# A change to a kernel

A Trainium2 kernel in raw Bass. Each change is traced through the code before it is run; then its result is given, and at the end why.

## The inputs

From the reference program:

~~~python
D_MODEL = 1024
BATCH = 1
SEQ = 256
DEPTH = 2
HY_WIDTH = 768
HY_EMB = 33
HY_FFN = 64
HY_FAST_DECAY_PCT = 0.3
HY_SLOW_DECAY_PCT = 1.5
HY_TARGET = 1e-2
HEAD_DIM = 64
ATT_GROUPS = ((128, 1), (512, 4), (2048, 16))
HEADS_PER_GROUP = 4
N_HEADS = HEADS_PER_GROUP * len(ATT_GROUPS)
ATT_WIDTH = N_HEADS * HEAD_DIM
ATT_OUT = HEADS_PER_GROUP * HEAD_DIM
ROPE_THETA = 10000.0
N_BRANCHES = 2
IN_SPLITS = (3 * HY_WIDTH, ATT_WIDTH, ATT_WIDTH, ATT_WIDTH, D_MODEL, D_MODEL)
IN_COLS = sum(IN_SPLITS)
N_EXPERTS = 16
N_GROUPS = 4
EXPERTS_PER_GROUP = N_EXPERTS // N_GROUPS
TOP_K = 2
D_EXPERT = 512
NORM_EPS = 1e-6
MASK_VALUE = -1e30
kernel_name = "hybrid_hyena_dilated_attn_grouped_moe_encoder"
_drawn_inputs = setup_inputs
def setup_inputs(seed: int = 0) -> dict:
    key = jax.random.key(seed)
    ks = iter(jax.random.split(key, 32))
    def nrm(shape, scale):
        return jax.random.normal(next(ks), shape, jnp.float32) * scale
    D, E, F = D_MODEL, N_EXPERTS, D_EXPERT
    C3 = 3 * HY_WIDTH
    return {
        "x": nrm((BATCH, SEQ, D), 1.0),
        "c": nrm((BATCH, D), 1.0),
        "norm1_g": 1.0 + nrm((DEPTH, D), 0.02),
        "norm2_g": 1.0 + nrm((DEPTH, D), 0.02),
        "w_ada": nrm((DEPTH, D, 6 * D), D ** -0.5),
        "b_ada": nrm((DEPTH, 6 * D), 0.02),
        "w_in": nrm((DEPTH, D, IN_COLS), D ** -0.5),
        "w_sc": nrm((DEPTH, 3, C3), 3 ** -0.5),
        "b_sc": nrm((DEPTH, C3), 0.02),
        "hf_w1": nrm((DEPTH, HY_EMB, HY_FFN), HY_EMB ** -0.5),
        "hf_b1": nrm((DEPTH, HY_FFN), 0.1),
        "hf_w2": nrm((DEPTH, HY_FFN, HY_FFN), HY_FFN ** -0.5),
        "hf_b2": nrm((DEPTH, HY_FFN), 0.1),
        "hf_w3": nrm((DEPTH, HY_FFN, HY_FFN), HY_FFN ** -0.5),
        "hf_b3": nrm((DEPTH, HY_FFN), 0.1),
        "hf_w4": nrm((DEPTH, HY_FFN, 2 * HY_WIDTH), 0.01),
        "hf_freq": 1.0 + nrm((DEPTH, HY_FFN), 0.01),
        "hy_bias": nrm((DEPTH, HY_WIDTH), 0.5),
        "w_br_h": nrm((DEPTH, HY_WIDTH, D), HY_WIDTH ** -0.5),
        "w_br_a": nrm((DEPTH, ATT_OUT, D), ATT_OUT ** -0.5),
        "w_out": nrm((DEPTH, D, D), D ** -0.5),
        "router_w": nrm((D, E), D ** -0.5),
        "router_bias": nrm((E,), 0.01),
        "moe_w1": nrm((DEPTH, E, D, F), D ** -0.5),
        "moe_w3": nrm((DEPTH, E, D, F), D ** -0.5),
        "moe_w2": nrm((DEPTH, E, F, D), F ** -0.5),
        "final_g": 1.0 + nrm((D,), 0.02),
    }
def setup_inputs(seed=0):
    import zlib
    import numpy as np
    out = dict(_drawn_inputs(seed))
    spreads = {}
    factors = {'hf_freq': 8.0, 'final_g': 2.796}
    for name, (base, spread) in spreads.items():
        noise = np.random.default_rng([zlib.crc32(name.encode()), seed]).standard_normal(out[name].shape)
        drawn = base * np.exp(spread * noise) if base else spread * noise
        out[name] = __import__('jax').numpy.asarray(drawn.astype(out[name].dtype))
    for name, factor in factors.items():
        out[name] = (out[name] * factor).astype(out[name].dtype)
    return out
~~~

## The kernel

This version passes the check below. Parts that the changes do not touch are left out, as marked.

~~~python
from contextlib import ExitStack
import numpy as np
import concourse.bass as bass
from concourse import mybir
F32 = mybir.dt.float32
I32 = mybir.dt.int32
ALU = mybir.AluOpType
ACT = mybir.ActivationFunctionType
AX = mybir.AxisListType
P = 128
D = 1024
SEQ = 256
DEPTH = 2
NT = SEQ // P
ND = D // P
HY = 768
NH_CH = HY // P
NSC = 3 * NH_CH
EMB = 33
FFN = 64
HD = 64
HALF = HD // 2
GROUPS = 3
HPG = 4
HEADS = GROUPS * HPG
# ... lines 26 to 31 stand in the diff
FE = 512
NF = FE // P
EPS = 1e-6
NEG = -1e30
STEPS = NE // 2
FIRST = (0, NE - 1)
CAP_FIRST = 64
# ... lines 39 to 42 left out
W = 512
HW2 = HY // 2
SCALE = HD ** -0.5
N_ADA = 6 * D // W
# ... lines 47 to 56 left out
C_ID = 0
C_CT = C_ID + P
C_ST = C_CT + NT * SEQ
C_IC = C_ST + NT * SEQ
C_IS = C_IC + NT * SEQ
# ... lines 62 to 68 stand in the diff
C_STEP = C_DESC + NE
C_SORTED = C_STEP + STEPS
C_BASE = C_SORTED + NE
C_CAP = C_BASE + NE
C_ALL = C_CAP + NE
R_N1 = 0
R_WSC = R_N1 + ND
R_BSC = R_WSC + 3 * NSC
# ... lines 77 to 85 left out
def constants():
    f64 = np.float64
    tab = np.zeros((P, C_ALL), f64)
    tab[:, C_ID:C_ID + P] = np.eye(P)
    tok = np.arange(SEQ)
# ... lines 91 to 96 left out
    for t in range(NT):
        rows = slice(t * P, (t + 1) * P)
# ... lines 99 to 101 left out
        tab[:, C_IS + t * SEQ:C_IS + (t + 1) * SEQ] = (sin * wt).T[rows] / (2 * SEQ)
    f32 = np.float32
    inv = f32(10000.0) ** (-np.arange(HALF, dtype=f32) / f32(HALF))
    ang = (tok.astype(f32)[None, :] * inv[:, None]).astype(f64)
# ... lines 106 to 118 stand in the diff
    tab[:, C_DESC:C_DESC + NE] = NE - np.arange(NE)
    tab[:, C_STEP:C_STEP + STEPS] = P * np.arange(STEPS) + 1
    tab[:, C_SORTED:C_SORTED + NE] = 1.0
    tab[:, C_BASE:C_BASE + NE] = 1.0
# ... lines 123 to 137 left out
def trunk_kernel(nc, t, out):
    with ExitStack() as ctx:
        def sb(name, shape, dt=F32):
            return ctx.enter_context(nc.sbuf_tensor(name, shape, dt))
        def sem(name):
            return ctx.enter_context(nc.semaphore(name))
        ring = [sb(f"ring{r}", [P, 8 * W]) for r in range(RING)]
        cst = sb("cst", [P, C_ALL])
        x = sb("x", [P, NT, D])
        xn = sb("xn", [P, NT, D])
        hT = sb("hT", [P, ND, SEQ])
        g1b = sb("g1b", [P, D])
        g2b = sb("g2b", [P, D])
        hy = sb("hy", [P, 5 * HY + 2 * NH_CH * SEQ])
        Kr = hy[:, 0:2 * HY].rearrange("p (m c) -> p m c", m=2)
        Ks = hy[:, 2 * HY:4 * HY].rearrange("p (m c) -> p m c", m=2)
        KX = hy[:, 4 * HY:5 * HY]
        x0T = hy[:, 5 * HY:5 * HY + NH_CH * SEQ].rearrange("p (c n) -> p c n", c=NH_CH)
        zvT = hy[:, 5 * HY + NH_CH * SEQ:5 * HY + 2 * NH_CH * SEQ].rearrange("p (c n) -> p c n", c=NH_CH)
# ... lines 157 to 175 left out
        rs = sb("rs", [P, NT])
        eps = sb("eps", [P, 1])
# ... lines 178 to 183 stand in the diff
        area = sb("area", [P, AREA])
        cut = [0]
        def region(size):
            a = area[:, cut[0]:cut[0] + size]
            cut[0] += size
            assert cut[0] <= AREA, cut[0]
            return a
        decay = region(2 * NT * HY).rearrange("p (b t c) -> p b t c", b=2, t=NT)
        fu = region(SEQ)
        fk = region(SEQ)
# ... lines 194 to 219 stand in the diff
        sel = region(NT * P).rearrange("p (t s) -> p t s", t=NT)
        selg = [region(NT * P).rearrange("p (t s) -> p t s", t=NT) for _ in range(2)]
# ... lines 222 to 231 left out
        score, biased, pair, tA, tB, oh1, oh2, oh, tC, tD, gate_, pos_, tE = range(13)
# ... lines 233 to 241 left out
        where = region(STEPS * 2 * NT).rearrange("p (s j) -> p s j", s=STEPS)
# ... lines 243 to 248 left out
        bank = [ctx.enter_context(nc.psum_tensor(f"bank{i}", [P, 512], F32)) for i in range(8)]
        ident = cst[:, C_ID:C_ID + P]
        ctab = cst[:, C_CT:C_CT + NT * SEQ].rearrange("p (t f) -> p t f", t=NT)
        stab = cst[:, C_ST:C_ST + NT * SEQ].rearrange("p (t f) -> p t f", t=NT)
        ictab = cst[:, C_IC:C_IC + NT * SEQ].rearrange("p (t f) -> p t f", t=NT)
        istab = cst[:, C_IS:C_IS + NT * SEQ].rearrange("p (t f) -> p t f", t=NT)
        rcos = cst[:, C_COS:C_COS + SEQ]
        rsin = cst[:, C_SIN:C_SIN + 2 * SEQ]
        tri = cst[:, C_TRI:C_TRI + P]
        ones = cst[:, C_ONE:C_ONE + P]
        iota = cst[:, C_IOTA:C_IOTA + P]
        desc = cst[:, C_DESC:C_DESC + NE]
        step0 = cst[:, C_STEP:C_STEP + STEPS]
# ... lines 262 to 270 stand in the diff
        s_small = sem("s_small")
        s_filter = sem("s_filter")
# ... lines 273 to 284 left out
        v_mod = sem("v_mod")
        v_A1 = sem("v_A1")
        v_A2 = sem("v_A2")
# ... lines 288 to 294 left out
        v_kx = sem("v_kx")
        a_sq = sem("a_sq")
        v_xn = sem("v_xn")
        p_tr = sem("p_tr")
# ... lines 299 to 301 left out
        v_u = sem("v_u")
        p_qk = sem("p_qk")
# ... lines 304 to 321 stand in the diff
        p_z = sem("p_z")
        v_z = sem("v_z")
        p_y = sem("p_y")
        v_y = sem("v_y")
        p_gate = sem("p_gate")
        a_gate = sem("a_gate")
        p_br = sem("p_br")
        v_br = sem("v_br")
# ... lines 330 to 378 left out
        def settle(eng):
            eng.sem_inc(s_settled, 1)
        block = ctx.enter_context(nc.Block())
        @block.sync
        def _(sp):
            for L in range(DEPTH):
# ... lines 385 to 391 stand in the diff
                used |= {("out", n): (p_wo, L * 4 + 2 * n + 2) for n in range(2)}
                for n, (kind, b) in enumerate(stream):
# ... lines 394 to 443 left out
        def _(pool):
            for L in range(DEPTH):
# ... lines 446 to 463 left out
                for dst, src in loads:
                    pool.dma_start(dst, src).then_inc(s_small, 16)
                pool.wait_ge(slot_in[0], (L * PER_SLOT + 1) * 16)
                pool.wait_ge(v_layer, L + 1)
                settle(pool)
                pool.dma_start(decay, t["decay"]).then_inc(s_filter, 16)
                pool.dma_start(hw4, t["hf_w4"][L, :, :]).then_inc(s_filter, 16)
# ... lines 471 to 479 stand in the diff
        def _(pe):
            def mm(dst, lhsT, rhs, start, stop):
                return pe.matmul(dst, lhsT, rhs, start=start, stop=stop, skip_group_check=True)
            pe.wait_ge(s_start, 16 * N_START)
            pe.transpose(bank[0][:, 0:ND], crow, ident[0:ND, 0:ND]).then_inc(p_c, 1)
            pe.wait_ge(v_c, 2)
            for L in range(DEPTH):
# ... lines 487 to 489 left out
                def block_of(kind, b):
                    return landed(at_[kind, b])[:, :].rearrange("p (k f) -> p k f", f=W)
# ... lines 492 to 495 left out
                pe.transpose(bank[6][0:FFN, 2 * P:2 * P + 4], hrow[:, :], ident[0:4, 0:4]).then_inc(p_vec, 1)
                def ada_post(n):
                    pe.wait_ge(v_ada, L * N_ADA + n + 1)
                    if n // 2 in (2, 5):
                        q = (n // 2 == 5) * 2 + n % 2
                        if q >= 1:
                            pe.wait_ge(v_mod, L * 4 + q)
                        mm(bank[7][:, :], ones, acc[:, n % 2, :], True, True).then_inc(p_mod, 1)
                    elif n // 2 in (3, 4):
                        half = slice(n % 2 * 64, n % 2 * 64 + 64)
                        for k in range(ND):
                            last = mm(bank[6][half, (n // 2) * ND + k:(n // 2) * ND + k + 1], acc[:, n % 2, k::ND],
                                      ones[:, 0:1], True, True)
                        last.then_inc(p_mod, 1)
                    else:
                        for j in range(4):
                            last = mm(bank[6][:, n * 4 + j:n * 4 + j + 1], acc[:, n % 2, j * P:(j + 1) * P],
                                      ones[:, 0:1], True, True)
                        last.then_inc(p_mod, 1)
# ... lines 515 to 574 left out
                for c in range(NSC):
                    w = block_of("in", c // 4)
                    if c >= 2:
                        pe.wait_ge(v_u, L * NSC + c - 1)
# ... lines 579 to 584 left out
                    if c % 2 and c >= 3:
                        ada(ada_after(c))
                        if c > 3:
                            ada_post(ada_after(c) - 1)
                    for u in taps_after(c):
                        taps(u)
                    for u in spectra_after(c):
# ... lines 592 to 598 stand in the diff
                    if g >= 2:
                        pe.wait_ge(v_qk, L * 6 + g - 1)
                    for xx in range(2):
                        for k in range(ND):
                            for hh in range(HPG):
                                a = o + hh * HD + xx * HALF
# ... lines 605 to 709 stand in the diff
                            pe.wait_ge(v_br, L * 8 + 2 * q + tt - 1)
                        for k in range(ks):
# ... lines 712 to 725 stand in the diff
                    if k % 4 == 0:
                        pe.wait_ge(v_br, L * 8 + 6 + k // 2)
                    for tt in range(NT):
                        last = pe.transpose(bank[4 + k // 2][:, (k % 2) * SEQ + tt * P:(k % 2) * SEQ + (tt + 1) * P],
                                            merged[:, tt, k * P:(k + 1) * P], ident)
                    if k % 2:
                        last.then_inc(p_mt, 1)
                for n in range(2):
                    w = block_of("out", n)
# ... lines 735 to 754 left out
                mm(bank[5][:, 2 * NE:3 * NE], ones, rb[oh][:, 1, :], False, True).then_inc(p_pos, 1)
# ... lines 756 to 873 left out
        def _(sc):
# ... lines 875 to 886 left out
            sc.activation(stat[:, 0, 0:ND], bank[0][:, 0:ND], ACT.Sigmoid).then_inc(a_c, 1)
            sc.wait_ge(s_start, 16 * N_START)
            for L in range(DEPTH):
                def squares(q):
# ... lines 891 to 897 left out
                    sc.activation(rs[:, :], ss[:, :], ACT.Sqrt, bias=eps[:, :]).then_inc(a_sq, 1)
# ... lines 899 to 903 left out
                for c in range(NSC):
                    sc.wait_ge(p_u, L * NSC + c + 1)
                    if c >= 2 * NH_CH + 1:
                        sc.wait_ge(v_u, L * NSC + c)
                    dst = x0T[:, c, :] if c < NH_CH else zvT[:, c - NH_CH, :] if c < 2 * NH_CH else tmp[:, 0:SEQ]
                    sc.activation(dst, bank[c % 2][:, 0:SEQ], ACT.Identity,
                                  bias=vT[:, R_BSC + c:R_BSC + c + 1],
                                  scale=vT[:, R_WSC + NSC + c:R_WSC + NSC + c + 1]).then_inc(a_u, 1)
                    for u in spectra_after(c):
                        b, m, n = u // 4, u // 2 % 2, u % 2
                        sc.wait_ge(p_ks, L * 9 + u + 1)
                        sc.activation((Kr, Ks)[b][:, m, n * HW2:(n + 1) * HW2], bank[2 + n][:, 0:HW2], ACT.Copy)\
# ... lines 916 to 951 stand in the diff
                      .then_inc(a_mt, 1)
                squares(1)
                sc.wait_ge(p_lg, L + 1)
                sc.activation(rt[score], bank[4][:, 0:NT * NE], ACT.Sigmoid).then_inc(a_lg, 1)
                def rows_to_h():
                    for k in range(4):
                        last = sc.activation(hg[:, k, :], bank[2][:, k * P:(k + 1) * P], ACT.Identity,
                                             bias=modT[:, 3 * ND + k:3 * ND + k + 1], scale=A2[:, k:k + 1])
# ... lines 960 to 962 left out
                for s in range(STEPS):
# ... lines 964 to 970 left out
                    sc.activation(selT, bank[1][:, 0:SEQ], ACT.Copy).then_inc(a_selT, 1)
# ... lines 972 to 1018 left out
        def _(dv):
# ... lines 1020 to 1033 left out
            def link(ins):
                count[0] += 1
                ins.then_inc(v_chain, 1)
                dv.wait_ge(v_chain, count[0])
            for L in range(DEPTH):
# ... lines 1039 to 1117 left out
                for c in range(NSC):
                    dv.wait_ge(a_u, L * NSC + c + 1)
# ... lines 1120 to 1130 left out
                    last.then_inc(v_u, 1)
# ... lines 1132 to 1142 left out
                dv.wait_ge(p_mod, (L + 1) * N_ADA)
                cols = slice(3 * ND, 5 * ND)
                link(dv.tensor_tensor(modT[:, cols], bank[6][:, cols], b2[:, :, :].rearrange("p a k -> p (a k)"), ALU.add))
                dv.scalar_tensor_tensor(A2[:, :], modT[:, 4 * ND:5 * ND], 1.0, n2[:, :],
# ... lines 1147 to 1247 stand in the diff
                        dv.wait_ge(p_br, L * 8 + 2 * q + tt + 1)
                        cols = slice((q % 2) * W, (q % 2 + 1) * W)
                        if q < 2:
                            dv.tensor_tensor(merged[:, tt, cols], bank[2 + tt][:, :], sg[:, q % 2, tt, :], ALU.mult)\
                              .then_inc(v_br, 1)
                        else:
                            link(dv.tensor_tensor(mtmp, bank[2 + tt][:, :], sg[:, q % 2, tt, :], ALU.mult))
                            dv.tensor_tensor(merged[:, tt, cols], merged[:, tt, cols], mtmp, ALU.add).then_inc(v_br, 1)
                            dv.wait_ge(v_br, L * 8 + 2 * q + tt + 1)
# ... lines 1257 to 1476 left out
~~~

## The check

Each version is built for the chip and then run in the instruction-level simulator with its race detector on. The run must end, and the outputs must be finite and agree with the reference within bounds. A version can fail by a data race, a semaphore race, a deadlock, NaN or inf, wrong values, a read of memory that it has not written, or a refusal by the build. The simulator fills memory that was never written with NaN and refuses most reads of bytes that still belong to an earlier tile.

## Change 1, to the kernel above

~~~diff
--- before.py
+++ after.py
@@ -26,6 +26,10 @@
 GW = HPG * HD
 RADIUS = 64
 DILATION = (1, 4, 16)
+CLASSES = DILATION[1]
+CLASS = SEQ // CLASSES
+KEYS = SEQ + 2 * CLASS
+UNITS = NT * HPG
 NE = 16
 NG = 4
 EPG = NE // NG
@@ -62,7 +66,7 @@
 C_COS = C_IS + NT * SEQ
 C_SIN = C_COS + SEQ
 C_MASK = C_SIN + 2 * SEQ
-C_TRI = C_MASK + (NT + 2) * SEQ
+C_TRI = C_MASK + NT * KEYS
 C_ONE = C_TRI + P
 C_IOTA = C_ONE + P
 C_DESC = C_IOTA + P
@@ -106,13 +110,13 @@
     tab[:, C_COS:C_COS + SEQ] = np.tile(np.cos(ang), (P // HALF, 1))
     tab[:, C_SIN:C_SIN + SEQ] = -np.tile(np.sin(ang), (P // HALF, 1))
     tab[:, C_SIN + SEQ:C_SIN + 2 * SEQ] = np.tile(np.sin(ang), (P // HALF, 1))
+    row, j = np.arange(P) % CLASS, np.arange(CLASS)
     for t in range(NT):
-        q = t * P + np.arange(P)
-        tab[:, C_MASK + t * SEQ:C_MASK + (t + 1) * SEQ] = np.where(np.abs(q[:, None] - tok[None, :]) <= RADIUS, 0, NEG)
-    for n, dil in enumerate(DILATION[1:]):
-        q = np.arange(P)
-        c = C_MASK + (NT + n) * SEQ
-        tab[:, c:c + SEQ] = np.where((q[:, None] - tok[None, :]) % dil == 0, 0, NEG)
+        c = C_MASK + t * KEYS
+        q = CLASSES * row + 2 * t + np.arange(P) // CLASS
+        tab[:, c:c + SEQ] = np.where(np.abs(q[:, None] - tok[None, :]) <= RADIUS, 0, NEG)
+        near = (row[:, None] - j[None, :]) % (DILATION[2] // CLASSES) == 0
+        tab[:, c + SEQ + CLASS:c + KEYS] = np.where(near, 0, NEG)
     tab[:, C_TRI:C_TRI + P] = np.triu(np.ones((P, P)), 1)
     tab[:, C_ONE:C_ONE + P] = 1.0
     tab[:, C_IOTA:C_IOTA + P] = np.arange(P)
@@ -178,6 +182,7 @@
         stat = sb("stat", [P, 12, 32])
         crow = stat[0:ND, 8:12, :].rearrange("k a b -> k (a b)")
         yatT = sb("yatT", [P, 2, SEQ])
+        prob = hy[:, 0:UNITS * KEYS].rearrange("p (u n) -> p u n", u=UNITS)
         order_i = sb("order_i", [P, NE], I32)
         over_i = sb("over_i", [P, 1], I32)
         AREA = 6656
@@ -194,26 +199,22 @@
         fh = region(SEQ)
         zpos = yatT[:, 0, :]
         hw4 = region(2 * HY)[0:FFN, :]
+        tmp = region(SEQ)
+        acc = region(2 * W).rearrange("p (b n) -> p b n", b=2)
         cut[0] = 0
         qr = region(GROUPS * 2 * SEQ).rearrange("p (g x n) -> p g x n", g=GROUPS, x=2)
         kr = region(GROUPS * 2 * SEQ).rearrange("p (g x n) -> p g x n", g=GROUPS, x=2)
-        vv = region(NT * HY).rearrange("p (t n) -> p t n", t=NT)
-        qm = xn[:, :, :].rearrange("p t d -> p (t d)").rearrange("p (x h n) -> p x h n", x=2, h=HPG)
-        sm_0 = region(2 * SEQ).rearrange("p (t n) -> p t n", t=NT)
-        tmp = region(2 * SEQ)
-        sm = [sm_0, tmp.rearrange("p (t n) -> p t n", t=NT)]
-        acc = area[:, cut[0]:cut[0] + 2 * W].rearrange("p (b n) -> p b n", b=2)
-        pT = region(2 * SEQ).rearrange("p (t n) -> p t n", t=NT)
-        yat = region(NT * GW).rearrange("p (t n) -> p t n", t=NT)
-        cut[0] = 0
-        ztok = region(NT * HY).rearrange("p (t c) -> p t c", t=NT)
-        Yr = region(2 * HY).rearrange("p (m c) -> p m c", m=2)
-        Ys = region(2 * HY).rearrange("p (m c) -> p m c", m=2)
+        v0 = region(NT * GW).rearrange("p (t n) -> p t n", t=NT)
+        v12 = region(CLASSES * GW).rearrange("p (r n) -> p r n", r=CLASSES)
+        turned = v12[:, 0:2, :].rearrange("p r n -> p (r n)").rearrange("p (x n) -> p x n", x=2)
+        crossed = v12[:, 2:4, :].rearrange("p r n -> p (r n)").rearrange("p (x n) -> p x n", x=2)
         ct = [region(HW2) for _ in range(4)]
+        pT = region(KEYS)
+        ztok = xn[:, :, :].rearrange("p t d -> p (t d)")[:, 0:NT * HY].rearrange("p (t c) -> p t c", t=NT)
+        sg = xn[:, :, :].rearrange("p t d -> p (t d)").rearrange("p (b t n) -> p b t n", b=2, t=NT)
         cut[0] = 0
         merged = region(NT * D).rearrange("p (t d) -> p t d", t=NT)
         mT = xn[:, :, :].rearrange("p t d -> p (t d)").rearrange("p (k n) -> p k n", k=ND)
-        sg = region(2 * NT * W).rearrange("p (b t n) -> p b t n", b=2, t=NT)
         mtmp = region(W)
         cut[0] = 0
         hg = hT[:, :, 0:P]
@@ -262,9 +263,7 @@
         is_sorted = cst[:, C_SORTED:C_SORTED + NE]
         base0 = cst[:, C_BASE:C_BASE + NE]
         cap0 = cst[:, C_CAP:C_CAP + NE]
-        def mask(g, qt):
-            c = C_MASK + (qt if g == 0 else NT + g - 1) * SEQ
-            return cst[:, c:c + SEQ]
+        mask = cst[:, C_MASK:C_MASK + NT * KEYS].rearrange("p (t n) -> p t n", t=NT)
         slot_in = [sem(f"slot_in{r}") for r in range(RING)]
         p_ada = sem("p_ada")
         s_start = sem("s_start")
@@ -304,18 +303,13 @@
         v_qk = sem("v_qk")
         p_v = sem("p_v")
         a_v = sem("a_v")
-        g_qm = sem("g_qm")
-        v_qm = sem("v_qm")
         p_s = sem("p_s")
         v_s = sem("v_s")
         a_p = sem("a_p")
+        v_p = sem("v_p")
         p_pt = sem("p_pt")
         a_pt = sem("a_pt")
         p_o = sem("p_o")
-        v_md = sem("v_md")
-        a_me = sem("a_me")
-        v_yat = sem("v_yat")
-        p_yat = sem("p_yat")
         a_yat = sem("a_yat")
         p_zt = sem("p_zt")
         a_zt = sem("a_zt")
@@ -385,7 +379,7 @@
                 used = {("ada", b): (p_ada, L * N_ADA + b + 1) for b in range(N_ADA)}
                 used |= {("in", b): (p_u, L * NSC + 4 * b + 4) for b in range(4)}
                 used |= {("in", 4): (p_qk, L * 6 + 1), ("in", 5): (p_qk, L * 6 + 3), ("in", 6): (p_qk, L * 6 + 5),
-                         ("in", 7): (p_v, L * 4 + 3), ("in", 8): (p_v, L * 4 + 4)}
+                         ("in", 7): (p_v, L * 3 + 1), ("in", 8): (p_v, L * 3 + 3)}
                 used |= {("in", IN_A + q): (p_gate, L * 8 + 2 * q + 2) for q in range(4)}
                 used |= {("brh", q): (p_br, L * 8 + 2 * q + 2) for q in range(2)}
                 used |= {("bra", 0): (p_br, L * 8 + 8)}
@@ -471,9 +465,6 @@
                 for n, g in ((2, g1b), (5, g2b)):
                     pool.dma_start(g[:, :], t["b_ada"][L, n * D:(n + 1) * D].rearrange("(a n) -> a n", a=1)
                                    .to_broadcast([P, D])).then_inc(s_gbias, 16)
-                pool.wait_ge(p_tr, L * 8 + 4)
-                settle(pool)
-                pool.memset(qm, 0.0).then_inc(g_qm, 1)
                 pool.wait_ge(p_br, (L + 1) * 8)
             pool.wait_ge(s_out, 16 * NT)
         @block.tensor
@@ -592,7 +583,7 @@
                         spectrum(u)
                     if c == C_NYQ:
                         nyquist()
-                for g in range(2 * GROUPS):
+                def project(g):
                     col = NSC * P + g * GW
                     b, o = col // W, col % W
                     w = block_of("in", b)
@@ -605,105 +596,130 @@
                                 last = mm(bank[4 + g % 2][hh * HALF:(hh + 1) * HALF, xx * SEQ:(xx + 1) * SEQ],
                                           w[:, k, a:a + HALF], hT[:, k, :], k == 0, k == ND - 1)
                     last.then_inc(p_qk, 1)
-                    if g == 0:
-                        ada_post(N_ADA - 1)
-                pe.wait_ge(v_mod, (L + 1) * 4)
-                pe.wait_ge(v_A2, L + 1)
-                for tt in range(NT):
-                    for half in range(2):
-                        b, o, n = (7, GW, GW) if half == 0 else (8, 0, W)
-                        w = block_of("in", b)
-                        for k in range(ND):
-                            last = mm(bank[6 + half][:, 0:n], hT[:, k, tt * P:(tt + 1) * P], w[:, k, o:o + n],
-                                      k == 0, k == ND - 1)
-                        last.then_inc(p_v, 1)
-                    if tt == 0:
-                        pe.wait_ge(a_v, L * 4 + 2)
-                pe.wait_ge(v_kx, (L + 1) * 2)
-                pe.wait_ge(v_u, (L + 1) * NSC)
-                pe.wait_ge(v_qk, (L + 1) * 6)
-                pe.wait_ge(a_v, (L + 1) * 4)
-                def scores(h):
-                    g = h // HPG
-                    pe.wait_ge(v_qm, L * GROUPS + g + 1)
-                    if h >= 2:
-                        pe.wait_ge(v_s, L * HEADS + h - 1)
-                    for qt in range(NT):
-                        for xx in range(2):
-                            last = mm(bank[h % 2][:, qt * SEQ:(qt + 1) * SEQ], qm[:, xx, h % HPG, qt * P:(qt + 1) * P],
-                                      kr[:, g, xx, :], xx == 0, xx == 1)
-                    last.then_inc(p_s, 1)
-                def attend(h):
-                    pe.wait_ge(a_p, L * HEADS + h + 1)
-                    if h >= 2:
-                        pe.wait_ge(a_pt, L * HEADS + h - 1)
-                    for qt in range(NT):
-                        for kt in range(NT):
-                            last = pe.transpose(bank[2 + h % 2][:, kt * SEQ + qt * P:kt * SEQ + (qt + 1) * P],
-                                                sm[h % 2][:, qt, kt * P:(kt + 1) * P], ident)
-                    last.then_inc(p_pt, 1)
-                def values(h):
-                    pe.wait_ge(a_pt, L * HEADS + h + 1)
-                    for qt in range(NT):
-                        for kt in range(NT):
-                            last = mm(bank[4 + 2 * qt + h // 8][:, (h % 8) * HD:(h % 8 + 1) * HD],
-                                      pT[:, kt, qt * P:(qt + 1) * P], vv[:, kt, h * HD:(h + 1) * HD],
-                                      kt == 0, kt == NT - 1)
-                    last.then_inc(p_o, 1)
-                scores(0)
-                for h in range(HEADS):
-                    if h + 1 < HEADS:
-                        scores(h + 1)
-                    if h:
-                        values(h - 1)
-                    attend(h)
-                values(HEADS - 1)
-                pe.wait_ge(v_yat, L + 1)
-                for c in range(2):
-                    for tt in range(NT):
-                        last = pe.transpose(bank[0][:, c * SEQ + tt * P:c * SEQ + (tt + 1) * P],
-                                            yat[:, tt, c * P:(c + 1) * P], ident)
-                last.then_inc(p_yat, 1)
-                for tt in range(NT):
-                    for half in range(2):
-                        for j in range(3):
-                            c = half * 3 + j
-                            last = pe.transpose(bank[1 + tt * 2 + half][:, j * P:(j + 1) * P],
-                                                zvT[:, c, tt * P:(tt + 1) * P], ident)
-                        last.then_inc(p_zt, 1)
-                pe.wait_ge(a_zt, (L + 1) * 4)
-                u = 0
-                for m in range(2):
-                    for n in range(2):
-                        if u >= 2:
-                            pe.wait_ge(v_z, L * 4 + u - 1)
-                        if u == 0:
-                            pe.wait_ge(a_yat, L + 1)
-                        for s, tab in enumerate((ctab, stab)):
-                            for tt in range(NT):
-                                last = mm(bank[2 * (u % 2) + s][:, 0:HW2], tab[:, tt, m * P:(m + 1) * P],
-                                          ztok[:, tt, n * HW2:(n + 1) * HW2], tt == 0, tt == NT - 1)
-                        last.then_inc(p_z, 1)
-                        u += 1
-                pe.wait_ge(v_z, (L + 1) * 4)
-                for c in range(NH_CH):
+                def conv_turn():
+                    pe.wait_ge(v_kx, (L + 1) * 2)
+                    pe.wait_ge(v_u, (L + 1) * NSC)
+                    for tt in range(NT):
+                        for half in range(2):
+                            for j in range(3):
+                                c = half * 3 + j
+                                last = pe.transpose(bank[tt * 2 + half][:, j * P:(j + 1) * P],
+                                                    zvT[:, c, tt * P:(tt + 1) * P], ident)
+                            last.then_inc(p_zt, 1)
+                def conv_spectrum(u):
+                    m, n = u // 2, u % 2
+                    if u == 0:
+                        pe.wait_ge(a_zt, (L + 1) * 4)
+                    if u >= 2:
+                        pe.wait_ge(v_z, L * 4 + u - 1)
+                    for s, tab in enumerate((ctab, stab)):
+                        for tt in range(NT):
+                            last = mm(bank[2 * (u % 2) + s][:, 0:HW2], tab[:, tt, m * P:(m + 1) * P],
+                                      ztok[:, tt, n * HW2:(n + 1) * HW2], tt == 0, tt == NT - 1)
+                    last.then_inc(p_z, 1)
+                def conv_back(c):
+                    if c == 0:
+                        pe.wait_ge(v_z, (L + 1) * 4)
                     if c >= 4:
                         pe.wait_ge(v_y, L * NH_CH + c - 3)
                     q = 0
-                    for spec, tab in ((Yr, ictab), (Ys, istab)):
+                    for spec, tab in ((Kr, ictab), (Ks, istab)):
                         for m in range(2):
-                            last = mm(bank[4 + c % 4][:, 0:SEQ], spec[:, m, c * P:(c + 1) * P], tab[:, m, :],
+                            last = mm(bank[c % 4][:, 0:SEQ], spec[:, m, c * P:(c + 1) * P], tab[:, m, :],
                                       q == 0, q == 3)
                             q += 1
                     last.then_inc(p_y, 1)
-                def gate(q):
+                project(0)
+                ada_post(N_ADA - 1)
+                conv_turn()
+                project(1)
+                conv_spectrum(0)
+                conv_spectrum(1)
+                project(2)
+                conv_spectrum(2)
+                conv_spectrum(3)
+                project(3)
+                for c in range(4):
+                    conv_back(c)
+                project(4)
+                for c in range(4, NH_CH):
+                    conv_back(c)
+                project(5)
+                def near_values():
+                    w = block_of("in", 7)
+                    for tt in range(NT):
+                        for k in range(ND):
+                            last = mm(bank[6][:, tt * GW:(tt + 1) * GW], hT[:, k, tt * P:(tt + 1) * P], w[:, k, GW:W],
+                                      k == 0, k == ND - 1)
+                    last.then_inc(p_v, 1)
+                def class_values(pair):
+                    w = block_of("in", 8)
+                    for r in range(2 * pair, 2 * pair + 2):
+                        for k in range(ND):
+                            for g in range(2):
+                                last = mm(bank[(7, 4)[pair]][g * CLASS:(g + 1) * CLASS, r % 2 * GW:(r % 2 + 1) * GW],
+                                          hT[:, k, :].rearrange("p (j r) -> p r j", r=CLASSES)[:, r, :],
+                                          w[:, k, g * GW:(g + 1) * GW], k == 0, k == ND - 1)
+                    last.then_inc(p_v, 1)
+                def scores(tt):
+                    if tt:
+                        pe.wait_ge(v_s, L * NT + tt)
+                    for xx in range(2):
+                        for hh in range(HPG):
+                            rows = slice(hh * HALF, (hh + 1) * HALF)
+                            mm(bank[hh][:, 0:SEQ], qr[rows, 0, xx, tt * P:(tt + 1) * P], kr[rows, 0, xx, :],
+                               xx == 0, xx == 1)
+                    for c in range(2):
+                        part = slice((2 * tt + c) * CLASS, (2 * tt + c + 1) * CLASS)
+                        for g in (1, 2):
+                            for xx in range(2):
+                                for hh in range(HPG):
+                                    rows = slice(hh * HALF, (hh + 1) * HALF)
+                                    last = mm(bank[hh][c * CLASS:(c + 1) * CLASS, SEQ + (g - 1) * CLASS:SEQ + g * CLASS],
+                                              qr[rows, g, xx, part], kr[rows, g, xx, part], xx == 0, xx == 1)
+                                    if (c, g, xx) == (1, 2, 1):
+                                        last.then_inc(p_s, 1)
+                def turn_prob(u):
+                    pe.wait_ge(v_p, L * UNITS + u + 1)
+                    if u:
+                        pe.wait_ge(a_pt, L * UNITS + u)
+                    for b in range(KEYS // P):
+                        last = pe.transpose(bank[5][:, b * P:(b + 1) * P], prob[:, u, b * P:(b + 1) * P], ident)
+                    last.then_inc(p_pt, 1)
+                def values(u):
+                    tt, hh = u // HPG, u % HPG
+                    pe.wait_ge(a_pt, L * UNITS + u + 1)
+                    rows, cols = slice(hh % 2 * HD, hh % 2 * HD + HD), slice(hh * HD, (hh + 1) * HD)
+                    o = hh // 2 * SEQ + tt * P
+                    for kt in range(NT):
+                        mm(bank[6][rows, o:o + P], v0[:, kt, cols], pT[:, kt * P:(kt + 1) * P], kt == 0, False)
+                    for c in range(2):
+                        last = mm(bank[6][rows, o + c * CLASS:o + (c + 1) * CLASS], v12[:, 2 * tt + c, cols],
+                                  pT[:, SEQ + c * CLASS:SEQ + (c + 1) * CLASS], False, True)
+                    last.then_inc(p_o, 1)
+                def gate(q, tt, half):
                     w = block_of("in", IN_A + q)
-                    for tt in range(NT):
-                        if q >= 1:
-                            pe.wait_ge(a_gate, L * 8 + 2 * q + tt - 1)
-                        for k in range(ND):
-                            last = mm(bank[tt][:, :], hT[:, k, tt * P:(tt + 1) * P], w[:, k, :], k == 0, k == ND - 1)
+                    if q >= 1 and half == 0:
+                        pe.wait_ge(a_gate, L * 8 + 2 * q + tt - 1)
+                    for k in range(4 * half, 4 * half + 4):
+                        last = mm(bank[(7, 4)[tt]][:, :], hT[:, k, tt * P:(tt + 1) * P], w[:, k, :],
+                                  k == 0, k == ND - 1)
+                    if half:
                         last.then_inc(p_gate, 1)
+                pe.wait_ge(v_mod, (L + 1) * 4)
+                pe.wait_ge(v_A2, L + 1)
+                near_values()
+                pe.wait_ge(v_qk, (L + 1) * 6)
+                pe.wait_ge(v_y, (L + 1) * NH_CH)
+                scores(0)
+                class_values(0)
+                scores(1)
+                class_values(1)
+                pe.wait_ge(a_v, (L + 1) * 3)
+                for u in range(UNITS):
+                    turn_prob(u)
+                    gate(u // 4, u // 2 % 2, u % 2)
+                    values(u)
                 def branch(q, w, src, ks, o):
                     for tt in range(NT):
                         if q >= 1:
@@ -712,14 +728,15 @@
                             last = mm(bank[2 + tt][:, :], src[:, k, tt * P:(tt + 1) * P], w[:, k, o:o + W],
                                       k == 0, k == ks - 1)
                         last.then_inc(p_br, 1)
-                pe.wait_ge(v_y, (L + 1) * NH_CH)
                 for q in range(2):
-                    gate(q)
                     wv = landed(at_["brh", q])[:, 0:NH_CH * W].rearrange("p (k f) -> p k f", f=W)
                     branch(q, wv, x0T, NH_CH, 0)
-                gate(2)
-                gate(3)
+                for q in (2, 3):
+                    for tt in range(NT):
+                        gate(q, tt, 0)
+                        gate(q, tt, 1)
                 wv = landed(at_["bra", 0])[:, 0:2 * D].rearrange("p (k f) -> p k f", f=D)
+                pe.wait_ge(a_yat, L + 1)
                 branch(2, wv, yatT, 2, 0)
                 branch(3, wv, yatT, 2, W)
                 for k in range(ND):
@@ -916,36 +933,45 @@
                           .then_inc(a_ks, 1)
                 for tt in range(NT):
                     for half in range(2):
-                        sc.wait_ge(p_v, L * 4 + 2 * tt + half + 1)
-                        o, n = (0, GW) if half == 0 else (GW, W)
-                        sc.activation(vv[:, tt, o:o + n], bank[6 + half][:, 0:n], ACT.Copy).then_inc(a_v, 1)
-                for h in range(HEADS):
-                    sc.wait_ge(v_s, L * HEADS + h + 1)
-                    for qt in range(NT):
-                        last = sc.activation(sm[h % 2][:, qt, :], sm[h % 2][:, qt, :], ACT.Exp,
-                                             bias=stat[:, 2, h * NT + qt:h * NT + qt + 1], scale=SCALE,
-                                             accum_out=stat[:, 1, h * NT + qt:h * NT + qt + 1])
-                    last.then_inc(a_p, 1)
-                    sc.wait_ge(p_pt, L * HEADS + h + 1)
-                    if h >= 1:
-                        sc.wait_ge(p_o, L * HEADS + h)
-                    sc.activation(pT[:, :, :].rearrange("p t n -> p (t n)"), bank[2 + h % 2][:, :], ACT.Copy)\
-                      .then_inc(a_pt, 1)
-                sc.wait_ge(v_md, L + 1)
-                sc.activation(stat[:, 4, 0:HEADS * NT], stat[:, 3, 0:HEADS * NT], ACT.Exp, scale=SCALE).then_inc(a_me, 1)
-                sc.wait_ge(p_yat, L + 1)
-                sc.activation(yatT[:, :, :].rearrange("p c n -> p (c n)"), bank[0][:, :], ACT.Copy).then_inc(a_yat, 1)
-                for tt in range(NT):
-                    for half in range(2):
                         sc.wait_ge(p_zt, L * 4 + 2 * tt + half + 1)
                         sc.activation(ztok[:, tt, half * HW2:(half + 1) * HW2],
-                                      bank[1 + tt * 2 + half][:, 0:HW2], ACT.Copy).then_inc(a_zt, 1)
-                for q in range(4):
+                                      bank[tt * 2 + half][:, 0:HW2], ACT.Copy).then_inc(a_zt, 1)
+                def weigh(tt):
+                    sc.wait_ge(v_s, L * NT + tt + 1)
+                    for u in range(tt * HPG, (tt + 1) * HPG):
+                        last = sc.activation(prob[:, u, :], prob[:, u, :], ACT.Exp, bias=stat[:, 2, u:u + 1],
+                                             scale=SCALE, accum_out=stat[:, 1, u:u + 1])
+                    last.then_inc(a_p, 1)
+                def keep_values(n, dst, src):
+                    sc.wait_ge(p_v, L * 3 + n + 1)
+                    sc.activation(dst.rearrange("p a n -> p (a n)"), src[:, :], ACT.Copy).then_inc(a_v, 1)
+                def open_gate(q, tt):
                     if q >= 2:
-                        sc.wait_ge(v_br, L * 8 + 2 * (q - 1))
-                    for tt in range(NT):
-                        sc.wait_ge(p_gate, L * 8 + 2 * q + tt + 1)
-                        sc.activation(sg[:, q % 2, tt, :], bank[tt][:, :], ACT.Sigmoid).then_inc(a_gate, 1)
+                        sc.wait_ge(v_br, L * 8 + 2 * (q - 2) + tt + 1)
+                    sc.wait_ge(p_gate, L * 8 + 2 * q + tt + 1)
+                    sc.activation(sg[:, q % 2, tt, :], bank[(7, 4)[tt]][:, :], ACT.Sigmoid).then_inc(a_gate, 1)
+                sc.wait_ge(v_qk, (L + 1) * 6)
+                keep_values(0, v0, bank[6])
+                weigh(0)
+                keep_values(1, v12[:, 0:2, :], bank[7])
+                weigh(1)
+                keep_values(2, v12[:, 2:4, :], bank[4])
+                for u in range(UNITS):
+                    sc.wait_ge(p_pt, L * UNITS + u + 1)
+                    if u:
+                        sc.wait_ge(p_o, L * UNITS + u)
+                    sc.activation(pT, bank[5][:, 0:KEYS], ACT.Copy).then_inc(a_pt, 1)
+                    if u % 2:
+                        open_gate(u // 4, u // 2 % 2)
+                sc.wait_ge(p_o, (L + 1) * UNITS)
+                for c in range(2):
+                    last = sc.activation(yatT[:, c, :].rearrange("p (j r) -> p r j", r=CLASSES),
+                                         bank[6][:, c * SEQ:(c + 1) * SEQ].rearrange("p (r j) -> p r j", r=CLASSES),
+                                         ACT.Copy)
+                last.then_inc(a_yat, 1)
+                for q in (2, 3):
+                    for tt in range(NT):
+                        open_gate(q, tt)
                 for j in range(4):
                     sc.wait_ge(p_mt, L * 4 + j + 1)
                     sc.activation(mT[:, 2 * j:2 * j + 2, :].rearrange("p k n -> p (k n)"), bank[4 + j][:, :], ACT.Copy)\
@@ -1147,101 +1173,79 @@
                                         ALU.add, ALU.mult).then_inc(v_A2, 1)
                 dv.wait_ge(v_A2, L + 1)
                 dv.wait_ge(v_u, (L + 1) * NSC)
-                for g in range(2 * GROUPS):
+                def rope(g):
                     dv.wait_ge(p_qk, L * 6 + g + 1)
                     dst = (qr if g < GROUPS else kr)[:, g % GROUPS, :, :]
                     src = bank[4 + g % 2]
-                    tv = tmp.rearrange("p (x n) -> p x n", x=2)
                     for xx in range(2):
-                        dv.tensor_tensor(dst[:, xx, :], src[:, xx * SEQ:(xx + 1) * SEQ], rcos, ALU.mult)
+                        dv.tensor_tensor(turned[:, xx, :], src[:, xx * SEQ:(xx + 1) * SEQ], rcos, ALU.mult)
                     for xx in range(2):
-                        last = dv.tensor_tensor(tv[:, xx, :], src[:, (1 - xx) * SEQ:(2 - xx) * SEQ],
+                        last = dv.tensor_tensor(crossed[:, xx, :], src[:, (1 - xx) * SEQ:(2 - xx) * SEQ],
                                                 rsin[:, xx * SEQ:(xx + 1) * SEQ], ALU.mult)
                     link(last)
-                    dv.tensor_tensor(dst, dst, tv, ALU.add).then_inc(v_qk, 1)
+                    if g == GROUPS:
+                        last = dv.tensor_tensor(dst, turned, crossed, ALU.add)
+                    else:
+                        for xx in range(2):
+                            last = dv.tensor_tensor(dst[:, xx, :].rearrange("p (r j) -> p r j", r=CLASSES),
+                                                    turned[:, xx, :].rearrange("p (j r) -> p r j", r=CLASSES),
+                                                    crossed[:, xx, :].rearrange("p (j r) -> p r j", r=CLASSES), ALU.add)
+                    last.then_inc(v_qk, 1)
                     dv.wait_ge(v_qk, L * 6 + g + 1)
-                dv.wait_ge(g_qm, L + 1)
-                for h in range(HEADS):
-                    g = h // HPG
-                    if h % HPG == 0:
-                        if h:
-                            dv.wait_ge(p_s, L * HEADS + h)
-                        for hh in range(HPG):
-                            rows = slice(hh * HALF, (hh + 1) * HALF)
-                            last = dv.tensor_copy(qm[rows, :, hh, :], qr[rows, g, :, :])
-                        last.then_inc(v_qm, 1)
-                    dv.wait_ge(p_s, L * HEADS + h + 1)
-                    if h >= 2:
-                        dv.wait_ge(p_pt, L * HEADS + h - 1)
-                    settle(dv)
-                    for qt in range(NT):
-                        last = dv.tensor_tensor_reduce(out=sm[h % 2][:, qt, :], in0=bank[h % 2][:, qt * SEQ:(qt + 1) * SEQ],
-                                                       in1=mask(g, qt), scale=1.0, scalar=-3e38, op0=ALU.add, op1=ALU.max,
-                                                       accum_out=stat[:, 0, h * NT + qt:h * NT + qt + 1])
-                    link(last)
-                    dv.tensor_scalar(stat[:, 2, h * NT:(h + 1) * NT], stat[:, 0, h * NT:(h + 1) * NT], -SCALE, None,
-                                     ALU.mult).then_inc(v_s, 1)
-                n8 = HPG * NT
-                m_ = stat[:, 0, 0:GROUPS * n8].rearrange("p (g a) -> p g a", g=GROUPS)
-                d_ = stat[:, 3, 0:GROUPS * n8].rearrange("p (g a) -> p g a", g=GROUPS)
-                e_ = stat[:, 4, 0:GROUPS * n8].rearrange("p (g a) -> p g a", g=GROUPS)
-                s_ = stat[:, 1, 0:GROUPS * n8].rearrange("p (g a) -> p g a", g=GROUPS)
-                w_ = stat[:, 5, 0:GROUPS * n8].rearrange("p (g a) -> p g a", g=GROUPS)
-                M_ = stat[:, 6, 0:n8]
-                dv.wait_ge(v_s, (L + 1) * HEADS)
-                link(dv.tensor_tensor(M_, m_[:, 0, :], m_[:, 1, :], ALU.max))
-                link(dv.tensor_tensor(M_, M_, m_[:, 2, :], ALU.max))
-                for g in range(GROUPS):
-                    last = dv.tensor_tensor(d_[:, g, :], m_[:, g, :], M_, ALU.subtract)
-                last.then_inc(v_md, 1)
-                dv.wait_ge(a_me, L + 1)
-                dv.wait_ge(a_p, (L + 1) * HEADS)
-                link(dv.tensor_scalar(stat[:, 1, 0:GROUPS * n8], stat[:, 1, 0:GROUPS * n8], 1e-30, None, ALU.max))
-                link(dv.tensor_tensor(stat[:, 5, 0:GROUPS * n8], stat[:, 4, 0:GROUPS * n8],
-                                      stat[:, 1, 0:GROUPS * n8], ALU.mult))
-                link(dv.tensor_tensor(M_, w_[:, 0, :], w_[:, 1, :], ALU.add))
-                link(dv.tensor_tensor(M_, M_, w_[:, 2, :], ALU.add))
-                link(dv.reciprocal(M_, M_))
-                for g in range(GROUPS):
-                    last = dv.tensor_tensor(w_[:, g, :], e_[:, g, :], M_, ALU.mult)
-                link(last)
-                dv.wait_ge(p_o, (L + 1) * HEADS)
-                for qt in range(NT):
-                    for g in range(GROUPS):
-                        for hh in range(HPG):
-                            h = g * HPG + hh
-                            o = bank[4 + 2 * qt + h // 8][:, (h % 8) * HD:(h % 8 + 1) * HD]
-                            dst = yat[:, qt, hh * HD:(hh + 1) * HD]
-                            wq = w_[:, g, hh * NT + qt:hh * NT + qt + 1]
-                            if g == 0:
-                                last = dv.tensor_scalar(dst, o, wq, None, ALU.mult)
-                            else:
-                                last = dv.scalar_tensor_tensor(dst, o, wq, dst, ALU.mult, ALU.add)
-                        if g < GROUPS - 1:
-                            link(last)
-                last.then_inc(v_yat, 1)
-                dv.wait_ge(v_kx, (L + 1) * 2)
-                u = 0
-                for m in range(2):
-                    for n in range(2):
-                        dv.wait_ge(p_z, L * 4 + u + 1)
-                        if u:
-                            dv.wait_ge(v_z, L * 4 + u)
-                        cols = slice(n * HW2, (n + 1) * HW2)
-                        zr, zs = bank[2 * (u % 2)][:, 0:HW2], bank[2 * (u % 2) + 1][:, 0:HW2]
-                        kx = KX[:, cols] if m == 0 else Kr[:, 1, cols]
-                        dv.tensor_tensor(ct[0], zr, Kr[:, m, cols], ALU.mult)
-                        dv.tensor_tensor(ct[1], zs, Ks[:, m, cols], ALU.mult)
-                        dv.tensor_tensor(ct[2], zr, Ks[:, m, cols], ALU.mult)
-                        link(dv.tensor_tensor(ct[3], zs, kx, ALU.mult))
-                        dv.tensor_tensor(Yr[:, m, cols], ct[0], ct[1], ALU.subtract)
-                        dv.tensor_tensor(Ys[:, m, cols], ct[2], ct[3], ALU.add).then_inc(v_z, 1)
-                        u += 1
-                for c in range(NH_CH):
+                def conv_product(u):
+                    m, n = u // 2, u % 2
+                    if u == 0:
+                        dv.wait_ge(v_kx, (L + 1) * 2)
+                    dv.wait_ge(p_z, L * 4 + u + 1)
+                    if u:
+                        dv.wait_ge(v_z, L * 4 + u)
+                    cols = slice(n * HW2, (n + 1) * HW2)
+                    zr, zs = bank[2 * (u % 2)][:, 0:HW2], bank[2 * (u % 2) + 1][:, 0:HW2]
+                    kx = KX[:, cols] if m == 0 else Kr[:, 1, cols]
+                    dv.tensor_tensor(ct[0], zr, Kr[:, m, cols], ALU.mult)
+                    dv.tensor_tensor(ct[1], zs, Ks[:, m, cols], ALU.mult)
+                    dv.tensor_tensor(ct[2], zr, Ks[:, m, cols], ALU.mult)
+                    link(dv.tensor_tensor(ct[3], zs, kx, ALU.mult))
+                    dv.tensor_tensor(Kr[:, m, cols], ct[0], ct[1], ALU.subtract)
+                    dv.tensor_tensor(Ks[:, m, cols], ct[2], ct[3], ALU.add).then_inc(v_z, 1)
+                def conv_out(c):
                     dv.wait_ge(p_y, L * NH_CH + c + 1)
                     link(dv.scalar_tensor_tensor(zvT[:, c, :], zvT[:, c, :], vT[:, R_HYB + c:R_HYB + c + 1],
-                                                 bank[4 + c % 4][:, 0:SEQ], ALU.mult, ALU.add))
+                                                 bank[c % 4][:, 0:SEQ], ALU.mult, ALU.add))
                     dv.tensor_tensor(x0T[:, c, :], x0T[:, c, :], zvT[:, c, :], ALU.mult).then_inc(v_y, 1)
+                def softmax(tt):
+                    part = slice(tt * HPG, (tt + 1) * HPG)
+                    for hh in range(HPG):
+                        u = tt * HPG + hh
+                        dv.wait_ge(p_s, L * UNITS + u + 1)
+                        settle(dv)
+                        last = dv.tensor_tensor_reduce(out=prob[:, u, :], in0=bank[hh][:, 0:KEYS], in1=mask[:, tt, :],
+                                                       scale=1.0, scalar=-3e38, op0=ALU.add, op1=ALU.max,
+                                                       accum_out=stat[:, 0, u:u + 1])
+                    link(last)
+                    dv.tensor_scalar(stat[:, 2, part], stat[:, 0, part], -SCALE, None, ALU.mult).then_inc(v_s, 1)
+                    dv.wait_ge(a_p, L * NT + tt + 1)
+                    link(dv.tensor_scalar(stat[:, 1, part], stat[:, 1, part], 1e-30, None, ALU.max))
+                    link(dv.reciprocal(stat[:, 3, part], stat[:, 1, part]))
+                    for u in range(tt * HPG, (tt + 1) * HPG):
+                        dv.tensor_scalar(prob[:, u, :], prob[:, u, :], stat[:, 3, u:u + 1], None, ALU.mult)\
+                          .then_inc(v_p, 1)
+                rope(0)
+                rope(1)
+                conv_product(0)
+                conv_product(1)
+                rope(2)
+                conv_product(2)
+                conv_product(3)
+                rope(3)
+                for c in range(4):
+                    conv_out(c)
+                rope(4)
+                for c in range(4, NH_CH):
+                    conv_out(c)
+                rope(5)
+                for tt in range(NT):
+                    softmax(tt)
                 for q in range(4):
                     for tt in range(NT):
                         dv.wait_ge(a_gate, L * 8 + 2 * q + tt + 1)
~~~

### Trace

1. The diff, hunk by hunk.
 - Constants: CLASSES=4, CLASS=64, KEYS=384, UNITS=8. The mask shrinks from 4*256 to 2*384 columns and is rebuilt.
 - `prob` aliases `hy[:, 0:3072]`.
 - Regions: `tmp` and `acc` move into the filter layout. `v0`, `v12`, `turned`, `crossed`, `ct`, `pT` follow `qr`/`kr`. `ztok` and `sg` move to `xn`. `mask` becomes a view.
 - Semaphores: g_qm, v_qm, v_md, a_me, v_yat and p_yat go; v_p comes. `used` for blocks 7 and 8 now counts p_v in threes. Pool drops the `qm` memset.
 - PE: projection is interleaved with the convolution on banks 0-3. Scores use banks 0-3, probabilities turn through bank 5, outputs go to bank 6, and gates go to `bank[(7, 4)[tt]]`.
 - ACT: weigh, keep_values, open_gate, yatT. DVE: rope, conv, softmax.

2. Does the area fit? Filter layout: 3072 + 3*256 + 1536 + 256 + 1024 = 6656, equal to AREA, and the assert permits it. Attention layout: 1536 + 1536 + 512 + 1024 + 4*384 + 384 = 6528. `prob` takes 3072 of `hy`, exactly Kr and Ks, and stops before KX.

3. Is the softmax the same function? Query position p of tile tt stands for token 4*(p%64) + 2*tt + p//64. That is the order `rope` stores for g=0, and the mask uses the same q. Keys of group 0 (g=3) stay in token order. Group 1 has radius 64*4=256, so its whole class is allowed and its columns stay 0. Group 2 needs the same residue mod 16, which is j equal mod 4 inside a class, as `near` says. The removed code merged the groups by exp(m_g-M) over a shared sum, which is one joint softmax. In `values`, block 2 of `pT` has partitions (g-1)*64+j, matching rows `g * CLASS` of `v12` filled by class_values. The yatT copy turns (r j) back into (j r). The values agree.

4. Do the PSUM flags survive? For bank hh, scores issues xx=0 then xx=1 for one region before starting the next, so no open group is cleared. class_values interleaves g=0 and g=1 on partitions 0-63 and 64-127, which are separate quadrants. `values` starts at kt=0 and closes with the c matmuls before the next start on those quadrants. The Trainium skill (PSUM page) makes clearing per bank and quadrant, so these sums stand. The p_s increment fires for four hh per tt, making 8 per layer, as softmax expects.

5. Aliases in the area. `turned` and `crossed` (3584..4608) overlay `fh` and `hw4`, whose PE readers precede project(0), and rope(0) waits p_qk. `ct` and `pT` (4608..6528) overlay `tmp` and `acc`. DVE waits `p_mod, (L + 1) * N_ADA` before conv_product, which covers the last reader, ada_post(11). ACT waits `v_qk, (L + 1) * 6` before writing `v0` and `v12`. Each pair is ordered.

6. Is `prob` written while Kr or Ks is still read? PE waits `v_y, (L + 1) * NH_CH` before scores(0), and softmax waits p_s, which comes after every conv_back. ACT exponentiates after v_s, DVE scales after a_p, and PE turns after v_p. In the conv, the in-place Kr write follows `link(...)` after all four products, and m=0 takes KX. This closes.

7. `xn` as `ztok` and `sg`. ACT writes ztok after p_zt, which PE posts after the norm transposes. The first sg write is at u=1, after all p_z matmuls. Reuse of sg by q=2 waits v_br 1 and 2, and by q=3 waits 3 and 4. Now mT also covers sg. mT j=0,1 overlay sg[0,0] and sg[0,1], last read at v_br 5 and 6; PE's wait for 6 precedes p_mt. j=2,3 overlay sg[1], covered by the wait for 8. This alias is closed.

8. Banks before the unit loop. Bank 6 takes near_values, read by ACT, then `values`; `a_v, (L + 1) * 3` stands between. Bank 7 and bank 4 take class_values, read by ACT, then gate; the same wait covers both. Bank 5 was read by rope(5), and v_qk 6 is awaited. `pT` is rewritten after `p_o, L * UNITS + u`, and bank 5 after a_pt.

9. Banks of the gates inside a layer. `gate(q, tt, 0)` waits a_gate 2q+tt-1. For q=3, tt=0 that is 5, so the read of bank 7 by gate(2,0) is done. For q=3, tt=1 it is 6, so gate(2,1)'s read of bank 4 is done. Then PE fills bank 4 for gate(3,1) and posts p_gate 8. ACT reads `bank[(7, 4)[tt]]` = bank[4] with Sigmoid and posts a_gate 8.

10. Who writes bank 4 next? After branch(2) and branch(3), the merged transposes write `bank[4 + k // 2]`, so k=0 writes bank 4. What orders this after ACT's read from step 9? The waits met by PE, for L=0, are, besides the one in `landed`: `a_yat` 1, which ACT posts before open_gate(2,0); branch(2) waits v_br 3 and 4; branch(3) waits v_br 5 and 6; k=0 waits `v_br` 6+0 = 6.

11. What does v_br 6 imply? DVE posts it for q=2, tt=1, having waited `a_gate` 2*2+1+1 = 6. The bank 4 read for q=3 is a_gate 8, awaited by DVE only before v_br 8. PE asks for 8 only at k=4, by which time k=0..3 have written banks 4 and 5. p_mt is awaited by ACT, which protects mT but does not hold PE back. No printed line carries a_gate 8 to PE before the bank 4 write.

12. Was this ordered earlier? The old gates used banks 0 and 1, disjoint from transpose banks 4-7, so v_br 6 needed to guard only `merged` columns 0..511. The move to bank 4 adds a dependence that wait does not carry. branch(3) matmuls probably give ACT time in practice, but elapsed PE work is no semaphore order. The Trainium skill (PSUM page) says TensorE and ScalarE touching the same bank and quadrant must be guarded, and that the chip raises a collision instead of arbitrating.

13. Is bank 7 alike? Its transposes are k=6,7, after the wait for v_br 8, which includes a_gate 8. Bank 6 was read into yatT, and a_yat is awaited. Only bank 4 is exposed, in each layer.

14. Forecast: space and arithmetic hold, and no circular wait appears. The ACT Sigmoid reading bank 4 for gate(3,1) and the PE transpose of merged k=0 into bank 4 are unordered on every schedule, even if they do not overlap in time. The race detector should report this in the first layer, before any value comparison.

Verdict before the run: it fails with a data race (chance of passing: 7 in 100).

### Result

The version failed with a data race.

~~~text
PsumBankConflict: PSUM bank conflict (core 0): PE WRITE(bank4) and the earlier Activation READ(bank4) both use PSUM bank 4, partitions 0-31, and nothing orders them: the earlier instruction is Activation instruction #72 and engine PE is only synchronized with Activation instructions through #70.
Prior Instruction I-6160 : ACT Activation wait:S[p_gate]>=8 out=[dt.float32@xn_set+1536:[[2048, 128], [1, 512]]] in=[dt.float32@bank4_set:[[512, 128], [1, 512]], 0, 1, 0] func=ActivationFunctionType.Sigmoid  update:S[a_gate]++1
Current Instruction I-2090 :  PE Matmult wait:S[v_br]>=6 out=[dt.float32@bank4_set:[[512, 128], [1, 128]]] in=[dt.float32@cst_set:[[4168, 128], [1, 128]], dt.float32@area_set:[[6656, 128], [1, 128]]] start_tensor_calc=True stop_tensor_calc=True is_transpose=True tile_size=(128, 128) tile_position=(0, 0) 
~~~

## Trying a fix

Steps 9 to 12 found this: Activation #72 is the Sigmoid read of bank 4 after p_gate 8, while PE's transpose waits only for v_br 6 and is synchronized with Activation through #70. PE must receive a_gate 8 before k=0; bank 7 is already covered.

~~~diff
--- before.py
+++ after.py
@@ -740,4 +740,5 @@
                 branch(2, wv, yatT, 2, 0)
                 branch(3, wv, yatT, 2, W)
+                pe.wait_ge(a_gate, (L + 1) * 8)
                 for k in range(ND):
                     if k % 4 == 0:
~~~

The count (L + 1) * 8 is reached when the last Sigmoid has read bank 4, so the first merged transpose follows it in both layers. That Sigmoid needs p_gate 8 and v_br 4, both obtainable before branch(3) ends, so no cycle appears. Banks 5, 6 and 7 already have waits. The remaining risk is a later fault, in the left-out routing code or the second layer, that the early stop hid. Chance of passing: 84 in 100.

The patched version passed the check.

The run confirms that PE's wait for `(L + 1) * 8` on `a_gate` orders the bank 4 read and adds no deadlock; the patched version was not run on a chip. It cures the fault. Given up is any overlap of the last Sigmoid with transposes k=0 to 3, of which k=2 and 3 write bank 5 and did not need this wait. Sending the gates of q=2 and 3 to banks 0 and 1 looks like another place, untested.

## Why change 1 failed

The deciding rule is in the Trainium skill (PSUM page): two engines on one bank and quadrant need ordering, since the hardware does not arbitrate. Before the change the gates used banks 0 and 1, apart from the transposes' banks 4 to 7, so no bank was shared. A chip has no order here either; an overlap would raise a collision and could corrupt data. Whether timing makes them overlap is not run.

The trace in hindsight. The forecast of the trace was right. Steps 9 to 11 decided it and hold: the wait before k=0 carries only `a_gate` 6. Step 11 spoke only for printed lines, while `landed` and other waits are left out; the message confirms that none supplied the order. Step 13's view of bank 6 agrees with the patched version, which passes. For bank 7 that run is no test, since the added wait for `a_gate` 8 also covers its last read; there the step rests on the printed wait for `v_br` 8 before k=4, which DVE posts after `a_gate` 8. That run also supports the area, alias and mask steps, in the simulator only.

To carry over. When a change moves a matmul output to another PSUM bank, find the accesses by other engines to the same bank and quadrant, before and after it and after the read of its result. Check that each pair is ordered, by a direct wait or through another engine. A wait for an earlier count may have sufficed only for the old bank.
